# A change to a kernel

A Trainium2 kernel in raw Bass. Each change is traced through the code before it is run; then its result is given, and at the end why.

## The inputs

From the reference program:

~~~python
D_MODEL = 1024
BATCH = 1
SEQ = 256
DEPTH = 1
CONV_WIDTH = 512
CONV_KERNEL = 31
N_HEADS = 8
QK_NOPE_DIM = 64
QK_ROPE_DIM = 32
V_HEAD_DIM = 64
Q_LORA_RANK = 384
KV_LORA_RANK = 256
ROPE_THETA = 10000.0
Q_BLOCK = 128
QK_HEAD_DIM = QK_NOPE_DIM + QK_ROPE_DIM
MLA_WIDTH = N_HEADS * V_HEAD_DIM
D_FF = 2816
FFN_KERNEL = 3
N_BRANCHES = 2
NORM_EPS = 1e-6
IN_SPLITS = (2 * CONV_WIDTH, Q_LORA_RANK, KV_LORA_RANK, QK_ROPE_DIM, N_BRANCHES * D_MODEL)
D_IN = 2 * CONV_WIDTH + Q_LORA_RANK + KV_LORA_RANK + QK_ROPE_DIM + N_BRANCHES * D_MODEL
DEPTH_2 = 2
CHUNK = 64
RMS_EPS = 1e-6
POOL_WINDOWS = (2, 4, 8, 16)
N_POOL_GROUPS = len(POOL_WINDOWS)
POOL_WIDTH = D_MODEL // 2
POOL_GROUP = POOL_WIDTH // N_POOL_GROUPS
CONV_CH = D_MODEL // 2
CONV_K = 3
MIX_IN0 = POOL_WIDTH + 3 * CONV_CH
HEAD_DIM = 64
N_Q_HEADS = D_MODEL // HEAD_DIM
N_KV_HEADS = 2
Q_PER_KV = N_Q_HEADS // N_KV_HEADS
WINDOW = 128
WINDOW_CHUNKS = -(-WINDOW // CHUNK)
N_BUCKETS = 32
MAX_DISTANCE = 128
def setup_inputs(seed=0):
    out = dict(first_inputs(seed))
    for name, value in second_inputs(seed + 1).items():
        if name != "x":
            out[name + "_2"] = value
    return out
def setup_inputs(seed=0):
    import zlib
    import numpy as np
    out = dict(_drawn_inputs(seed))
    spreads = {}
    factors = {'conv_ln_b': 2.702,
     'q_norm_g': 8.0,
     'kv_norm_g': 3.246,
     'ev_norm_ffn_2': 3.09,
     'od_norm_mix_2': 3.952,
     'od_sinks_2': 64.0,
     'od_b_o_2': 10.242,
     'od_norm_ffn_2': 2.67,
     'final_norm_2': 23.222,
     'od_b_qkv_2': 3.76}
    for name, (base, spread) in spreads.items():
        noise = np.random.default_rng([zlib.crc32(name.encode()), seed]).standard_normal(out[name].shape)
        drawn = base * np.exp(spread * noise) if base else spread * noise
        out[name] = __import__('jax').numpy.asarray(drawn.astype(out[name].dtype))
    for name, factor in factors.items():
        out[name] = (out[name] * factor).astype(out[name].dtype)
    return out
~~~

## The kernel

This version passes the check below. Parts that the changes do not touch are left out, as marked.

~~~python
import concourse.bass as bass
from concourse import mybir
from contextlib import ExitStack
import numpy as np
P = 128
T = 256
D = 1024
KD = D // P
CW = 512
TAPS = 31
PADC = TAPS // 2
QR, KVR = 384, 256
# ... lines 13 to 23 left out
EPS = 1e-6
SCALE1 = float(96) ** -0.5
SCALE2 = float(64) ** -0.5
class Plan:
# ... lines 28 to 31 left out
        self.at = {}
# ... lines 33 to 36 left out
    def put(self, width, matrix, row, cols):
        if self.used + width > GW:
            self.fresh()
        off = self.used
        self.fill[-1].append((off, width, matrix, row, cols))
        self.used += width
# ... lines 43 to 47 left out
def spread(first, count, before=0, after=0):
    return [-1] * before + list(range(first, first + count)) + [-1] * after
def make_plan():
    p = Plan()
    at = p.at
# ... lines 53 to 58 left out
    rope0 = kv0 + KVR
# ... lines 60 to 63 left out
    for i in range(KVR // P):
# ... lines 65 to 77 left out
    for k in range(KVR // P):
        p.put(512, "w_ukv", k * P, values)
    at["v1"] = len(p.jobs)
    for t in range(2):
        p.jobs.append([(g, k * 512, k) for k in range(KVR // P)])
    head_jobs = {}
    def heads(a, b):
        p.fresh()
        for h in range(a, b):
# ... lines 87 to 89 left out
            p.tile("w_ukv", KVR // P, spread(h * P, 64, 0, 64))
# ... lines 91 to 102 left out
        at[name] = len(p.jobs)
        for i in range(ntiles):
            p.tile(matrix, ktiles, spread(i * P, P), whole)
    linear("mla_out", "w_mla_out", 4, KD)
# ... lines 107 to 131 left out
    for kv in range(2):
        p.tile("od_w_qkv_2", KD, spread(1024 + kv * 64, 64) * 2)
# ... lines 134 to 142 left out
AT = PLAN.at
# ... lines 144 to 146 left out
WHOLE = [0] + list(range(PLAN.jobs[AT["v1"]][0][0], PLAN.jobs[AT["mla_out"]][0][0]))
# ... lines 148 to 204 left out
SQ = {"x": 0, "q": 8, "kv": 11, "ln": 13, "h2": 17, "f": 25, "h4": 33, "od": 41}
STAT_OF = {SQ["h2"]: 1, SQ["f"]: 6, SQ["h4"]: 7, SQ["od"]: 8}
# ... lines 207 to 213 left out
def program(nc, wall, x_d, params_d, consts_d, pos_d, onehot_d, relb_d, poolw_d, recip_d, fgain_d,
# ... lines 215 to 217 left out
    MUL, ADD, SUB, MAX = ALU.mult, ALU.add, ALU.subtract, ALU.max
    ctx = ExitStack()
    with ctx:
        top = [(nc.sbuf_base + 63) // 64 * 64]
        def place(name, shape, dt, at=None):
# ... lines 223 to 241 left out
        rlat = place("rlat", [P, T], f32)
        rsq = place("rsq", [P, T], f32)
        ssum = place("ssum", [P, T], f32)
        var = place("var", [P, T], f32)
        par = place("par", [P, NPARAM], f32)
        con = place("con", [P, NCONST], f32)
        ones = place("ones", [P, P], f32)
# ... lines 249 to 349 left out
        bank = [psum[:, i, :] for i in range(8)]
        ident = con[:, CC["ident"]:CC["ident"] + P]
        before = con[:, CC["before"]:CC["before"] + P]
# ... lines 353 to 364 left out
        sq_done, stat_done, stat_read = sem("sq_done"), sem("stat_done"), sem("stat_read")
# ... lines 366 to 372 left out
        xg1_done, values_zeroed = sem("xg1_done"), sem("values_zeroed")
# ... lines 374 to 382 left out
        ang_ready, rope_sin, rope_ready = sem("ang_ready"), sem("rope_sin"), sem("rope_ready")
        ang_step = sem("ang_step")
# ... lines 385 to 470 left out
        def _(pool):
            pool.memset(ones[:], 1.0).then_inc(ones_set, 1)
            steps = [0]
            def add(dst, a, b, done):
                nc.gpsimd.tensor_tensor(dst, a, b, ADD).then_inc(done, 1)
            def sum_squares(first):
                for c in range(1, KD):
                    pool.wait_ge(sq_done, first + c + 1)
                    if c == 1:
                        if steps[0]:
                            pool.wait_ge(stat_done, STAT_OF[first])
                        add(ssum[:], sq[:, 0, :], sq[:, 1, :], pool_step)
                    else:
                        pool.wait_ge(pool_step, steps[0])
                        add(ssum[:], ssum[:], sq[:, c, :], summed if c == KD - 1 else pool_step)
                    steps[0] += c < KD - 1
            sum_squares(SQ["x"])
            turned_by = [0]
            def angle(ins):
                ins.then_inc(ang_step, 1)
                turned_by[0] += 1
                pool.wait_ge(ang_step, turned_by[0])
            po = nc.gpsimd
            a0, a1, a2 = ang[:, 0, :], ang[:, 1, :], ang[:, 2, :]
            pool.wait_ge(con_loaded, 32)
            angle(po.tensor_copy(a0, posi[:]))
            angle(po.tensor_scalar(a0, a0, con[:, CC["inv_freq"]:CC["inv_freq"] + 1], None, MUL))
            MAGIC = 12582912.0
            angle(po.tensor_scalar(a1, a0, float(1 / (2 * np.pi)), MAGIC, MUL, ADD))
            angle(po.tensor_scalar(a1, a1, MAGIC, None, SUB))
            two_pi = 2 * np.pi
            c1 = 6.28125
            c2 = float(np.float32(round((two_pi - c1) * 2 ** 22) / 2 ** 22))
            c3 = float(np.float32(two_pi - c1 - c2))
            for part in (c1, c2, c3):
                angle(po.tensor_scalar(a2, a1, -part, None, MUL))
                angle(po.tensor_tensor(a0, a2, a0, ADD))
            PI = 3.1415925
            angle(po.tensor_scalar(a1, a0, PI, -PI, ALU.min, MAX))
            po.tensor_scalar(a2, a1, 0.0, None, MAX)
            angle(po.tensor_scalar(a0, a1, 0.0, None, ALU.min))
            angle(po.tensor_tensor(a2, a2, a0, SUB))
            po.tensor_scalar(a2, a2, -1.0, float(np.pi / 2), MUL, ADD).then_inc(ang_ready, 1)
            pool.wait_ge(rope_sin, 2)
            pool.memset(tq[0:64, :], 1.0)
            angle(po.tensor_copy(cosb[:], ropet[:, 1, :]))
# ... lines 517 to 522 stand in the diff
            pool.dma_start(onehot[:], onehot_d).then_inc(table_loaded, 16)
            pool.dma_start(relb[:], relb_d).then_inc(table_loaded, 16)
            sum_squares(SQ["h2"])
            pool.memset(zeros[:], 0.0).then_inc(zeros_set, 1)
            pool.wait_ge(zeros_set, 1)
            pool.dma_start(rows_in[P:, :].rearrange("(b p) d -> p b d", p=P),
                           zeros[:].rearrange("p (a d) -> p a d", a=1).broadcast_to([P, 2 * NE + 1, D])
                           ).then_inc(rows_zeroed, 16)
            pool.dma_start(rows_out[(NE + 1) * P:, :].rearrange("(b p) d -> p b d", p=P),
                           zeros[:].rearrange("p (a d) -> p a d", a=1).broadcast_to([P, NE, D])
                           ).then_inc(rows_zeroed, 16)
            for i in range(2 * NF):
                pool.wait_ge(f_side, i + 1)
                add(facc[:, i // 2 % 2, i % 2, :], facc[:, i // 2 % 2, i % 2, :], fside[:, i // 2 % 2, i % 2, :], f_pool)
            pool.wait_ge(f_pool, 2 * NF)
            pool.wait_ge(rows_zeroed, 32)
            pool.dma_start(recip[:], recip_d).then_inc(late, 16)
            pool.dma_start(poolw[:], poolw_d).then_inc(late, 16)
            pool.wait_ge(table_out, 1)
            pool.dma_start(scratch.rearrange("q h r -> h q r"),
                           ttab[:].rearrange("h (a r) -> h a r", a=1).broadcast_to([NH2, P, 384])
                           ).then_inc(table_rep, 16)
            for c in range(KD):
                pool.wait_ge(sq2_done, c + 1)
                if c:
                    pool.wait_ge(sq_done, SQ["f"] + c + 1)
                    if c == 1:
                        pool.wait_ge(stat_done, STAT_OF[SQ["f"]])
                    else:
                        pool.wait_ge(pool_step, steps[0])
                    add(ssum[:], sq[:, 0, :] if c == 1 else ssum[:], sq[:, c, :], summed if c == KD - 1 else pool_step)
                    steps[0] += c < KD - 1
                if c == 0:
                    nc.gpsimd.tensor_copy(rlat[:], sq2[:, 0, :]).then_inc(summed2, 1)
                else:
                    pool.wait_ge(summed2, c)
                    add(rlat[:], rlat[:], sq2[:, c % 2, :], summed2)
# ... lines 560 to 571 left out
            for q in range(4):
                i = 3 - q
                pool.wait_ge(u_copied, q + 1)
                src, dst = pu[:, i, :], pa
                for step in range(i + 1):
                    sh = 1 << step
                    window(nc.gpsimd.tensor_tensor(dst[:, 16:PP], src[:, 16:PP], src[:, 16 - sh:PP - sh], ADD))
                    src, dst = dst, (pb_ if dst is pa else pa)
                window(nc.gpsimd.tensor_tensor(dst[:, 16:PP], src[:, 16:PP], recip[:, i, :], MUL))
                nc.gpsimd.tensor_tensor(pooled[:, i, :], dst[:, 16:PP], pu[:, i, 16:PP], SUB).then_inc(pooled_done, 1)
                pool.wait_ge(pooled_done, q + 1)
            for name in ("h4", "od"):
                sum_squares(SQ[name])
# ... lines 585 to 588 left out
            for first_head in (0, NH2 // 2):
                for part, first, cols, src in ((low, 0, slice(128, 320), 127), (high, 64, slice(192, KX), 127 + 64),
                                               (low, 0, slice(0, 64), 255), (high, 64, slice(0, 128), 255)):
                    width = cols.stop - cols.start
                    pool.dma_start(btab[part, first_head:first_head + NH2 // 2, cols],
                                   bass.AP(scratch.tensor, first * skew + src + first_head * 384,
                                           [[skew, 64], [384, NH2 // 2], [1, width]])
# ... lines 596 to 611 left out
            for t in range(2):
                for r, dst in enumerate((yrow1, yrow2)):
                    i = 2 * t + r
                    pool.indirect_dma_start(out=dst[:, t, :], out_offset=None, in_=rows_out,
# ... lines 616 to 618 left out
        def _(pe):
            stat = [0]
# ... lines 621 to 629 left out
            def piece(i, xh, xl, ready=None, moving=None):
# ... lines 631 to 634 left out
                for g, off, k in tiles:
                    once(lo_done, TURN[g] + 1)
                    if ready is not None:
                        once(*ready(k))
# ... lines 639 to 652 left out
            def job(n, xh, xl, ready=None, moving=None):
                while at_piece[0] < len(PIECES) and PIECES[at_piece[0]][0] == n:
                    piece(at_piece[0], xh, xl, ready, moving)
                    at_piece[0] += 1
            def whole_job(n, x, ready):
                if n >= 4:
                    wait_drained(pe, n - 4)
                for g, off, k in PLAN.jobs[n]:
                    once(w_loaded[g % NW], 16 * (g // NW + 1))
                    once(*ready(k))
                    mm = nc.tensor.matmul(jb(n), wraw[:, g % NW, off:off + P], x[:, k, :], start=(k == 0),
                                          stop=(k == PLAN.jobs[n][-1][2]))
                mm.then_inc(jobs_done, 1)
                at_piece[0] += 1
            def whole_values(t):
                n = AT["v1"] + t
                wait_drained(pe, n - 4)
                for g, off, k in PLAN.jobs[n]:
                    once(w_loaded[g % NW], 16 * (g // NW + 1))
                    once(lat_normed, 3 + k + 1)
                    mm = nc.tensor.matmul(bank[n % 4][:, :], lat[:, 3 + k, t * P:(t + 1) * P],
                                          wraw[:, g % NW, off:off + 512], start=(k == 0), stop=(k == 1))
                mm.then_inc(jobs_done, 1)
                at_piece[0] += 1
            def job_pair(n, xh, xl, ready):
                for last in (False, True):
                    for m in (n, n + 1):
                        if not last:
                            wait_drained(pe, m - 4)
                        for g, off, k in PLAN.jobs[m][KD - 1:] if last else PLAN.jobs[m][:KD - 1]:
                            once(lo_done, TURN[g] + 1)
                            once(*ready(k))
                            s = TURN[g] % NS
                            mm = three(jb(m), whi[:, s, off:off + P], wlo[:, s, off:off + P], xh[:, k, :], xl[:, k, :],
                                       k == 0, k == KD - 1)
# ... lines 688 to 699 stand in the diff
                sums([sq[:, c, :] for c in range(n)], lambda c: (sq_done, first + c + 1))
            def summed_squares(count):
                sums([ssum[:]], lambda c: (summed, count))
            pe.wait_ge(ones_set, 1)
            first = lambda k: (h_lo, k + 1)
            for n in range(2):
                whole_job(n, xg1, lambda k: (xg1_done, k + 1))
            summed_squares(1)
            for n in range(2, AT["latent"] + 5):
                job(n, ah, al, first)
            pe.wait_ge(con_loaded, 32)
            for n in range(5, 7):
                job(AT["latent"] + n, ah, al)
# ... lines 713 to 719 stand in the diff
                whole_values(t)
            def project(h):
                whole_job(HJ[h], lat, lambda k: (lat_normed, k + 1))
                whole_job(HJ[h] + 1, lat[:, 3:5, :], lambda k: (lat_normed, 3 + k + 1))
            def scores(h):
                wait_drained(pe, HJ[h] + 1)
                if h >= 2:
                    pe.wait_ge(exp_done, 2 * h - 2)
                for t in range(2):
                    mm = nc.tensor.matmul(bank[4 + 3 * (h % 2)][:, t * T:(t + 1) * T], qhd[:, h % 3, t * P:(t + 1) * P],
                                          khd[:, h % 3, :], start=True, stop=True)
                mm.then_inc(s_done, 1)
            def flip(h):
                pe.wait_ge(prob_done, 2 * h + 2)
                if h:
                    pe.wait_ge(pt_done, h)
                for kt in range(2):
                    for t in range(2):
                        mm = nc.tensor.transpose(bank[5][:, kt * T + t * P:kt * T + (t + 1) * P],
                                                 prob[:, h % 2, t, kt * P:(kt + 1) * P], ident)
                mm.then_inc(tr_done, 1)
            def weigh(p):
                pe.wait_ge(pt_done, 2 * p + 2)
                if p:
                    pe.wait_ge(o_lo, p)
                for a in range(2):
                    for kt in range(2):
                        mm = nc.tensor.matmul(bank[6][:, 0:T], vpad1[:, kt, (2 * p + a) * P:(2 * p + a + 1) * P],
                                              probT[:, a, kt, :], start=(a == 0 and kt == 0), stop=(a == 1 and kt == 1))
                mm.then_inc(pv_done, 1)
            def gate(j):
                whole_job(GJ[j], xg1, lambda k: (xg1_done, k + 1))
            for h in range(0, 3):
                project(h)
            scores(0); gate(5); scores(1); gate(6); flip(0); scores(2)
# ... lines 755 to 760 left out
            sums([acc[:, c, :] for c in range(4)], lambda c: (conv_step, 4 * TAPS))
            gate(13)
            squares(4, SQ["ln"])
            gate(14)
            gate(15)
            for i in range(KD):
                job(AT["mla_out"] + i, oh, ol, lambda k: (o_lo, k + 1))
# ... lines 768 to 780 left out
            pe.wait_ge(stat_read, stat[0])
            pe.wait_ge(summed, 3)
            nc.tensor.matmul(bank[7][:, 0:T], ones[:], ssum[:], start=True, stop=True)
            pe.wait_ge(summed2, KD)
            nc.tensor.matmul(bank[7][:, T:2 * T], ones[:], rlat[:], start=True, stop=True).then_inc(stat_done, 1)
            stat[0] += 1
# ... lines 787 to 789 left out
            def pool_mix(q):
                i = 3 - q
                pe.wait_ge(pooled_done, q + 1)
                if q == 3:
                    pe.wait_ge(stat_read, stat[0])
# ... lines 795 to 934 left out
            nc.tensor.matmul(count[:, 8:16], ones[:], selm[:, 0, :], start=False, stop=True)
            nc.tensor.matmul(count[:, 16:24], ones[:], selm[:, 0, :], start=True, stop=False)
            nc.tensor.matmul(count[:, 16:24], ones[:], selm[:, 1, :], start=False, stop=True).then_inc(slot_mm, 1)
# ... lines 938 to 1012 left out
        def _(act):
# ... lines 1014 to 1023 left out
            def split_to(g):
                while g_at[0] < GS and SPLITS[g_at[0]] <= g + 2:
                    split_hi()
            stats = [0]
            def std():
# ... lines 1029 to 1031 left out
                sc.activation(var[:], var[:], ACT.Sqrt).then_inc(std_done, 1)
            def operand_chunk(c, gain):
                sc.activation(ah[:, c, :], xres[:, c, :], ACT.Copy, scale=gain).then_inc(h_hi, 1)
                sc.activation(sq[:, c, :], xres[:, c, :], ACT.Square).then_inc(sq_done, 1)
            def last_granule(n):
                return PLAN.jobs[n][-1][0]
            def split_past(n):
                split_to(last_granule(n) + (RELEASE[last_granule(n)] == ("job", n + 1)))
# ... lines 1040 to 1043 left out
            split_to(-1)
# ... lines 1045 to 1053 left out
            for c in range(5):
# ... lines 1055 to 1057 left out
                sc.activation(sq[:, c, :], lat[:, c, :], ACT.Square).then_inc(sq_done, 1)
            split_to(last_granule(AT["latent"] + 6))
            std()
            split_to(last_granule(GJ[0]))
# ... lines 1062 to 1070 left out
                    if h >= 2:
                        act.wait_ge(tr_done, h - 1)
                    sc.activation(prob[:, h % 2, t, :], bank[4 + 3 * (h % 2)][:, t * T:(t + 1) * T], ACT.Exp,
                                  bias=st[:, h % 2, 2 + t:3 + t], scale=SCALE1, accum_out=st[:, h % 2, 4 + t:5 + t]
                                  ).then_inc(exp_done, 1)
            def turned(h):
                act.wait_ge(tr_done, h + 1)
                if h >= 2:
                    act.wait_ge(pv_done, h // 2)
                sc.activation(probT[:, h % 2, :, :].rearrange("p a b -> p (a b)"), bank[5][:, :], ACT.Copy
                              ).then_inc(pt_done, 1)
            def weighed(p):
                act.wait_ge(pv_done, p + 1)
                sc.activation(oh[:, p, :], bank[6][:, 0:T], ACT.Copy).then_inc(o_hi, 1)
            for j in range(5):
                gate(j)
            for t in range(2):
                n = AT["v1"] + t
                wait_job(act, n)
                act.wait_ge(values_zeroed, 1)
                src = bank[n % 4].rearrange("p (h c) -> p h c", h=4)
                dst = vpad1[:, t, :].rearrange("p (h c) -> p h c", h=4)
                sc.activation(dst[:, :, 0:64], src[:, :, 0:64], ACT.Copy)
                sc.activation(dst[:, :, 192:256], src[:, :, 64:128], ACT.Copy).then_inc(drained[n % 4], 1)
            softmax(0); softmax(1); turned(0); softmax(2); turned(1); softmax(3)
            weighed(0); turned(2); softmax(4); turned(3); softmax(5)
            weighed(1); turned(4); softmax(6); turned(5); softmax(7)
            weighed(2); turned(6); turned(7); weighed(3)
            first_mla = PLAN.jobs[AT["mla_out"]][0][0]
            split_to(first_mla - 2)
            for c in range(4):
                act.wait_ge(xc_done, c + 1)
                if c == 0:
                    act.wait_ge(pv_done, 4)
                sc.activation(sq[:, c, :], acc[:, c, :], ACT.Square).then_inc(sq_done, 1)
            split_to(first_mla - 1)
# ... lines 1107 to 1112 stand in the diff
                              scale=pcol("conv_ln_g", c)).then_inc(ln_silu, 1)
            wait_job(act, GJ[15])
            for c in range(4):
                act.wait_ge(ln_silu, c + 1)
# ... lines 1117 to 1123 stand in the diff
                act.wait_ge(m_sum, i + 1)
                sc.activation(mh[:, i, :], gates[:, i, :], ACT.Copy).then_inc(m_hi, 1)
            residual = [0]
            def take(phase, gain, second=None):
                for i in range(KD):
                    if i < KD - 1:
                        split_past(AT[phase] + i)
                    else:
                        split_to(last_granule(AT[phase] + i))
                    residual[0] += 1
                    act.wait_ge(x_new, residual[0])
                    operand_chunk(i, gain(i))
                    if second is not None:
                        if i >= 2:
                            act.wait_ge(summed2, i - 1)
                        sc.activation(sq2[:, i % 2, :], xres[:, i, :], ACT.Square, scale=pcol(second, i)).then_inc(sq2_done, 1)
                split_past(AT[phase] + KD - 1)
            take("w_out", lambda c: pcol("norm2_g", c))
            std()
            act.wait_ge(pads_set, 1)
            for i in range(NF + 2):
                if i < NF:
                    n = AT["up1"] + 2 * i
                    split_past(n + 1)
                    for a in range(2):
                        wait_drained(act, n + a)
                        if i >= 2:
                            act.wait_ge(f_prod, i - 1)
                        sc.activation(facc[:, i % 2, a, :], fpad[:, i % 2, a, 1:T + 1], ACT.Identity,
                                      scale=pcol("ffn_dw_w", (NF * 2) + a * NF + i),
                                      bias=pcol("ffn_dw_b", a * NF + i)).then_inc(f_tap, 1)
                        sc.activation(fside[:, i % 2, a, :], fpad[:, i % 2, a, 0:T], ACT.Copy,
                                      scale=pcol("ffn_dw_w", a * NF + i)).then_inc(f_side, 1)
                if 1 <= i <= NF:
                    act.wait_ge(f_acc, 2 * i - 1)
# ... lines 1159 to 1168 left out
            sc.activation(var[:], var[:], ACT.Sqrt).then_inc(rstd_sqrt, 1)
            for i in range(4):
                split_to(last_granule(AT["mix"] + 2 * i))
# ... lines 1172 to 1176 left out
            for q in range(4):
                split_to(last_granule(AT["mix"] + 8 + 2 * q))
# ... lines 1179 to 1198 left out
            sc.activation(rlat[:, 0:1], ident[:, 0:1], ACT.Exp)
            act.wait_ge(keys_zeroed, 1)
            for kv in range(2):
                n = AT["k2"] + kv
                split_past(n)
                wait_drained(act, n)
                for a in range(2):
                    h = slice(64 * a, 64 * a + 64)
                    sc.activation(k2[h, 2 * kv + a, :], kk[h, kv, :], ACT.Identity,
                                  bias=par[h, COL["bk"] + kv:COL["bk"] + kv + 1]).then_inc(key_biased, 1)
# ... lines 1209 to 1248 left out
            for i in range(KD):
                split_to(last_granule(AT["w_o"] + i))
# ... lines 1251 to 1326 left out
            act.wait_ge(flag_ready, 1)
            over = act.value_load(flag[0:1, 0:1])
            with act.If(over > 0):
                with act.Fori(NE, 2 * NE) as E:
                    expert(E)
                results(2 * NE)
            with act.Else():
                results(NE)
            for t in range(2):
                act.wait_ge(added, 2 * t + 2)
                sc.activation(junk[:] if t == 0 else outb[:, 1, :], xtm[:, t, :], ACT.Square,
                              accum_out=rs[:, 8 + t:9 + t]).then_inc(fin_sq, 1)
            act.wait_ge(fin_var, 1)
            sc.activation(rs[:, 12:14], rs[:, 10:12], ACT.Sqrt).then_inc(fin_std, 1)
        @block.vector
        def _(v):
            ve = nc.vector
            g_at = [0]
            chain = [0]
            stats = [0]
            stats_read = [0]
            def link(ins):
                ins.then_inc(vstep, 1)
                chain[0] += 1
                v.wait_ge(vstep, chain[0])
            def lo(dst, value, hi):
                return ve.tensor_tensor(dst, value, hi.bitcast(f32), SUB)
            def split_next():
                i = g_at[0]
                g_at[0] += 1
                v.wait_ge(hi_done, i + 1)
                lo(wlo[:, i % NS, :], wraw[:, SPLITS[i] % NW, :], whi[:, i % NS, :]).then_inc(lo_done, 1)
            def split_to(g):
                while g_at[0] < GS and SPLITS[g_at[0]] <= g + 2:
                    split_next()
            def last_granule(n):
# ... lines 1363 to 1374 stand in the diff
                link(ve.reciprocal(dst[:], var[:]))
            def normalise(n, dst, src, gain, first, scale, done):
                for c in range(n):
                    ve.scalar_tensor_tensor(dst(c), src(c), pcol(gain, first + c), scale[:], MUL, MUL).then_inc(done, 1)
            low_chunks = [0]
            def operand_low(c, gain):
                low_chunks[0] += 1
                v.wait_ge(h_hi, low_chunks[0])
                ve.scalar_tensor_tensor(al[:, c, :], xres[:, c, :], gain(c), ah[:, c, :].bitcast(f32), MUL, SUB
                                        ).then_inc(h_lo, 1)
            def lows(n, dst, value, hi, ready, done):
                for c in range(n):
                    v.wait_ge(ready[0], ready[1] + c + 1)
                    lo(dst[:, c, :], value(c), hi[:, c, :]).then_inc(done, 1)
            v.wait_ge(x_loaded, 16)
            v.wait_ge(par_loaded, 16)
            for c in range(KD):
                ve.tensor_scalar(xg1[:, c, :], xres[:, c, :], pcol("norm1_g", c), None, MUL).then_inc(xg1_done, 1)
            for c in range(KD):
                operand_low(c, lambda c: pcol("norm1_g", c))
            link(ve.tensor_tensor(gfg[:], par[:, COL["norm_f_g"]:COL["norm_f_g"] + KD],
                                  par[:, COL["ev_norm_mix_2"]:COL["ev_norm_mix_2"] + KD], MUL))
            link(ve.memset(u[:], 0.0))
            link(ve.tensor_scalar(nsk[:], par[:, COL["sinks"]:COL["sinks"] + NH2], -1.0, None, MUL))
            link(ve.tensor_tensor(rgain[:], par[:, COL["router"]:COL["router"] + KD * NE].rearrange("p (k e) -> p k e", k=KD),
                                  par[:, COL["od_norm_ffn_2"]:COL["od_norm_ffn_2"] + KD].rearrange("p (k a) -> p k a", a=1)
                                  .broadcast_to([P, KD, NE]), MUL))
            split_to(-1)
            inverse_std(D, rstd)
            conv_at = [0]
            def conv(count):
                for _ in range(count):
                    m = conv_at[0]
                    if m >= 4 * TAPS:
                        return
                    conv_at[0] += 1
                    pair, rest = divmod(m, 2 * TAPS)
                    tap, c = rest // 2, 2 * pair + rest % 2
                    if tap == 0:
                        v.wait_ge(glu_done, c + 1)
                        ve.tensor_scalar(acc[:, c, :], u[:, c, 0:T], pcol("conv_dw_w", c), pcol("conv_dw_b", c),
                                         MUL, ADD).then_inc(conv_step, 1)
                    else:
                        v.wait_ge(conv_step, m - 1)
                        ve.scalar_tensor_tensor(acc[:, c, :], u[:, c, tap:tap + T], pcol("conv_dw_w", 4 * tap + c),
                                                acc[:, c, :], MUL, ADD).then_inc(conv_step, 1)
            def drain(n, dst, scale=None):
                wait_job(v, n)
                ve.tensor_tensor(dst, jb(n), (rstd if scale is None else scale)[:], MUL).then_inc(drained[n % 4], 1)
            for i in range(4):
                split_to(i)
                drain(2 * i, u[:, i, PADC:PADC + T])
                drain(2 * i + 1, gsig[:, i, :])
                v.wait_ge(gate_sig, i + 1)
# ... lines 1429 to 1435 stand in the diff
                drain(n, lat[:, c, :])
                split_past(n)
                conv(2)
            v.wait_ge(rope_ready, 1)
            link(ve.tensor_tensor(cosb[:], cosb[:], rstd[:], MUL))
            link(ve.tensor_tensor(sinb[:], sinb[:], rstd[:], MUL))
            wait_job(v, AT["latent"] + 5)
            link(ve.tensor_tensor(kr[:], jb(AT["latent"] + 5), cosb[:], MUL))
            v.sem_inc(drained[(AT["latent"] + 5) % 4], 1)
            wait_job(v, AT["latent"] + 6)
            link(ve.tensor_tensor(sinb[:], jb(AT["latent"] + 6), sinb[:], MUL))
            v.sem_inc(drained[(AT["latent"] + 6) % 4], 1)
            link(ve.tensor_tensor(kr[:], kr[:], sinb[:], ADD))
            split_to(last_granule(AT["latent"] + 6))
            inverse_std(QR, rlat)
            normalise(3, lambda c: lat[:, c, :], lambda c: lat[:, c, :], "q_norm_g", 0, rlat, lat_normed)
            split_to(last_granule(GJ[0]))
            def gate(j):
                split_to(last_granule(GJ[j]))
                drain(GJ[j], gates[:, j, :])
                conv(3)
                split_past(GJ[j])
            def head_in(h):
                wait_job(v, HJ[h])
                if h >= 3:
                    v.wait_ge(s_done, h - 2)
                ve.tensor_tensor(qhd[:, h % 3, :], jb(HJ[h]), tq[:], MUL).then_inc(drained[HJ[h] % 4], 1)
                wait_job(v, HJ[h] + 1)
                ve.tensor_tensor(khd[:, h % 3, :], jb(HJ[h] + 1), kr[:], ADD).then_inc(drained[(HJ[h] + 1) % 4], 1)
            def maxima(h):
                v.wait_ge(s_done, h + 1)
                s_ = st[:, h % 2, :]
                ve.tensor_reduce(s_[:, 0:2], bank[4 + 3 * (h % 2)].rearrange("p (t k) -> p t k", t=2), AX.X, MAX
                                 ).then_inc(max_done, 1)
                v.wait_ge(max_done, h + 1)
                ve.tensor_scalar(s_[:, 2:4], s_[:, 0:2], -SCALE1, None, MUL).then_inc(neg_done, 1)
            def probabilities(h):
                v.wait_ge(exp_done, 2 * h + 2)
                s_ = st[:, h % 2, :]
                link(ve.reciprocal(s_[:, 8:10], s_[:, 4:6]))
                for t in range(2):
                    ve.tensor_scalar(prob[:, h % 2, t, :], prob[:, h % 2, t, :], s_[:, 8 + t:9 + t], None, MUL
                                     ).then_inc(prob_done, 1)
            def weighed(p):
# ... lines 1480 to 1486 stand in the diff
            def plain_gate(j):
                drain(GJ[j], gates[:, j, :])
            conv(8)
            for h in range(3):
                head_in(h); conv(3)
            maxima(0); conv(3); probabilities(0); conv(3); plain_gate(5)
            maxima(1); conv(3); probabilities(1); conv(3); plain_gate(6)
            maxima(2); conv(2); head_in(3); probabilities(2); conv(1); head_in(4); conv(2)
            maxima(3); conv(2); head_in(5); probabilities(3); conv(2); weighed(0); conv(5); plain_gate(7)
            conv(2); maxima(4); conv(3); probabilities(4); conv(3); plain_gate(8)
            conv(1); maxima(5); conv(2); head_in(6); probabilities(5); conv(2); weighed(1); conv(1); head_in(7)
            conv(2); maxima(6); conv(3); probabilities(6); conv(3); plain_gate(9)
            conv(1); maxima(7); conv(3); probabilities(7); conv(3); plain_gate(10)
            conv(2); weighed(2); conv(7); plain_gate(11)
            conv(4 * TAPS); plain_gate(12); weighed(3)
            stats_read[0] += 1
            v.wait_ge(stat_done, stats_read[0])
            for c in range(4):
                ve.scalar_tensor_tensor(acc[:, c, :], bank[7][:, 0:T], -1.0 / CW, acc[:, c, :], MUL, ADD
                                        ).then_inc(xc_done, 1)
            v.wait_ge(xc_done, 4)
            v.sem_inc(stat_read, 1)
            first_mla = PLAN.jobs[AT["mla_out"]][0][0]
            split_to(first_mla - 2)
            plain_gate(13)
            inverse_std(CW, rlat)
            for c in range(4):
                v.wait_ge(sq_done, SQ["ln"] + c + 1)
                ve.tensor_tensor(acc[:, c, :], acc[:, c, :], rlat[:], MUL).then_inc(xn_done, 1)
            split_to(first_mla - 1)
# ... lines 1517 to 1532 stand in the diff
                                        ).then_inc(drained[n % 4], 1)
                wait_drained(v, n)
                wait_drained(v, AT["mla_out"] + i)
                ve.tensor_tensor(gates[:, i, :], gates[:, i, :], gates[:, 8 + i, :], ADD).then_inc(m_sum, 1)
                if i:
                    v.wait_ge(m_hi, i)
                    lo(ml[:, i - 1, :], gates[:, i - 1, :], mh[:, i - 1, :]).then_inc(m_lo, 1)
            v.wait_ge(m_hi, KD)
            lo(ml[:, KD - 1, :], gates[:, KD - 1, :], mh[:, KD - 1, :]).then_inc(m_lo, 1)
            def residual(phase, gain=None, bias=None, ahead=None):
                for i in range(KD):
                    n = AT[phase] + i
                    split_to(last_granule(n))
                    if ahead is not None:
                        v.wait_ge(norm_done, i + 1)
                    wait_job(v, n)
                    if bias is None:
                        ve.tensor_tensor(xres[:, i, :], jb(n), xres[:, i, :], ADD).then_inc(x_new, 1)
                    else:
                        ve.scalar_tensor_tensor(xres[:, i, :], jb(n), pcol(bias, i), xres[:, i, :], ADD, ADD
                                                ).then_inc(x_new, 1)
                    if i and gain is not None:
                        operand_low(i - 1, gain)
                    if ahead is not None and i % 2 == 0 and i + 2 < KD:
                        ahead(i // 2 + 1)
                    if i < KD - 1:
                        split_past(n)
                if gain is not None:
                    operand_low(KD - 1, gain)
                split_past(AT[phase] + KD - 1)
            residual("w_out", lambda c: pcol("norm2_g", c))
            link(ve.memset(fpad[:], 0.0))
            v.sem_inc(pads_set, 1)
            inverse_std(D, rstd)
            def ffn_low(i, base):
                v.wait_ge(f_hi, base + i + 1)
                lo(fl[:, i, :], fprod[:, i % 2, :], fh[:, i, :]).then_inc(f_lo, 1)
            for i in range(NF + 3):
# ... lines 1571 to 1576 left out
                if i < NF:
                    n = AT["up1"] + 2 * i
                    split_to(last_granule(n))
                    for a in range(2):
                        drain(n + a, fpad[:, i % 2, a, 1:T + 1])
                if 1 <= i <= NF:
                    for a in range(2):
                        v.wait_ge(f_pool, 2 * i - 1 + a)
                        ve.scalar_tensor_tensor(facc[:, (i - 1) % 2, a, :], fpad[:, (i - 1) % 2, a, 2:2 + T],
                                                pcol("ffn_dw_w", 4 * NF + a * NF + i - 1), facc[:, (i - 1) % 2, a, :],
                                                MUL, ADD).then_inc(f_acc, 1)
# ... lines 1588 to 1592 left out
            split_to(last_granule(AT["mix"]))
            stats_read[0] += 1
            v.wait_ge(stat_done, stats_read[0])
            link(ve.tensor_scalar(var[:], bank[7][:, 0:T], EPS / D, EPS * EPS, MUL, ADD))
            link(ve.scalar_tensor_tensor(rsq[:], bank[7][:, T:2 * T], 1.0 / D, var[:], MUL, ADD))
            ve.reciprocal(rsq[:], rsq[:]).then_inc(rsq_done, 1)
            v.wait_ge(rsq_done, 1)
            def normalise_two(i):
                for c in (2 * i, 2 * i + 1):
                    ve.scalar_tensor_tensor(xres[:, c, :], xres[:, c, :], pcol("norm_f_g", c), rlat[:], MUL, MUL
                                            ).then_inc(norm_done, 1)
            def mid_norm():
                ve.tensor_scalar(var[:], bank[7][:, 0:T], 1.0 / D, EPS, MUL, ADD).then_inc(var2_done, 1)
                v.wait_ge(var2_done, 1)
                v.sem_inc(stat_read, 1)
            def mixer_conv(i):
# ... lines 1609 to 1612 left out
                for tap in (1, 2):
                    link(ve.scalar_tensor_tensor(zc[:, i, :], z[:, i, tap:tap + T], pcol("ev_conv_w_2", 4 * tap + i),
                                                 zc[:, i, :], MUL, ADD))
# ... lines 1616 to 1618 left out
            for i in range(4):
# ... lines 1620 to 1622 left out
                split_to(last_granule(n))
# ... lines 1624 to 1637 left out
            for q in range(4):
# ... lines 1639 to 1648 left out
                split_to(last_granule(n))
# ... lines 1650 to 1655 left out
                if q == 1:
                    v.wait_ge(rstd_sqrt, 2)
                    link(ve.reciprocal(rlat[:], var[:]))
# ... lines 1659 to 1663 left out
            inverse_std(D, rstd)
            for i in range(NF):
                n = AT["up2"] + 2 * i
                split_to(last_granule(n))
# ... lines 1668 to 1680 left out
            inverse_std(D, rstd)
            for i in range(3):
                n = AT["k2"] + i
                split_to(last_granule(n))
# ... lines 1685 to 1691 left out
            def values():
                v.wait_ge(keys_zeroed, 2)
                v.wait_ge(values_turned, 1)
                for a in range(2):
                    dst = v2[:, :, :].rearrange("p t (kv c) -> p t kv c", kv=2)[:, :, :, 192 * a:192 * a + 64]
                    ve.tensor_copy(dst, bank[7][:, 0:T].rearrange("p (t kv j) -> p t kv j", t=2, kv=2))
            def before_exp(p):
# ... lines 1699 to 1702 left out
                ve.scalar_tensor_tensor(s2[:, p % 2, :, :], psum[:, 4:6, 0:KX], SCALE2, btab[:, 2 * p:2 * p + 2, :], MUL, ADD
# ... lines 1704 to 1713 left out
                ve.tensor_tensor(s_[:, 12:16].rearrange("p (a t) -> p a t", a=2), sinks, neg, ADD).then_inc(neg_done, 1)
            def after_exp(p):
                s_ = st[:, p % 2, :]
                v.wait_ge(exp_done, 2 * NH1 + 5 * p + 5)
                link(ve.tensor_tensor(s_[:, 8:12], s_[:, 8:12], s_[:, 12:16], ADD))
# ... lines 1719 to 1766 left out
            for i in range(KD):
                n = AT["w_o"] + i
                split_to(last_granule(n))
                wait_job(v, n)
                ve.scalar_tensor_tensor(xres[:, i, :], jb(n), pcol("od_b_o_2", i), xres[:, i, :], ADD, ADD
# ... lines 1772 to 1784 left out
            link(ve.tensor_tensor(cmp1[:], cmp1[:], cmp2[:], ADD))
            link(ve.tensor_reduce(rank[:], cmp1[:], AX.X, ADD))
# ... lines 1787 to 1789 left out
            link(ve.tensor_tensor(rs[:, 12:14], rs[:, 8:10], rs[:, 10:12], ADD))
            ve.tensor_scalar(rs[:, 12:14], rs[:, 12:14], 1.0 / D, EPS, MUL, ADD).then_inc(tok_var, 1)
# ... lines 1792 to 1794 left out
            link(ve.tensor_tensor(row[:], counts, first_row.rearrange("p (t e) -> p t e", t=2), ADD))
            link(ve.tensor_tensor(row[:], row[:], spill[:], ADD))
            link(ve.tensor_tensor(row[:], row[:], selm[:], MUL))
            ve.tensor_reduce(rsum[:], row[:], AX.X, ADD)
# ... lines 1799 to 1823 left out
            link(ve.tensor_reduce(rs[:, 4:6], ex[:], AX.X, ADD))
            link(ve.reciprocal(rs[:, 6:8], rs[:, 4:6]))
            link(ve.tensor_tensor(comb[:], ex[:], rs[:, 6:8].rearrange("p (t a) -> p t a", a=1).broadcast_to([P, 2, NE]), MUL))
            for r in range(2):
                link(ve.tensor_tensor(ex[:], row[:], rr[:, :, r:r + 1].broadcast_to([P, 2, NE]), ALU.is_equal))
                link(ve.tensor_tensor(ex[:], ex[:], comb[:], MUL))
                link(ve.tensor_reduce(wrow[:, 2 * r:2 * r + 2], ex[:], AX.X, ADD))
# ... lines 1831 to 1869 left out
            for t in range(2):
                for r, src in enumerate((yrow1, yrow2)):
# ... lines 1872 to 1874 left out
                    ve.scalar_tensor_tensor(xtm[:, t, :], src[:, t, :], wrow[:, 2 * r + t:2 * r + t + 1], xtm[:, t, :],
                                            MUL, ADD).then_inc(added, 1)
            v.wait_ge(fin_sq, 2)
            ve.tensor_scalar(rs[:, 10:12], rs[:, 8:10], 1.0 / D, EPS, MUL, ADD).then_inc(fin_var, 1)
# ... lines 1879 to 1885 left out
def pack_weights(w):
    wall = np.zeros((GD + NE * BODY + 2, P, GW), np.float32)
    for g, fill in enumerate(PLAN.fill):
        for off, width, name, row, cols in fill:
# ... lines 1890 to 1907 left out
def pack_params(a):
    bqkv = a["od_b_qkv_2"][0]
    bk = np.stack([bqkv[1024 + kv * 64:1088 + kv * 64] for kv in (0, 0, 1, 1)])
# ... lines 1911 to 1969 left out
~~~

## The check

Each version is built for the chip and then run in the instruction-level simulator with its race detector on. The run must end, and the outputs must be finite and agree with the reference within bounds. A version can fail by a data race, a semaphore race, a deadlock, NaN or inf, wrong values, a read of memory that it has not written, or a refusal by the build. The simulator fills memory that was never written with NaN and refuses most reads of bytes that still belong to an earlier tile. The race detector takes semaphore waits and drains, with what follows from them, as order. Queue order serves between TensorE's matmuls and transposes, except in the row-tile case below; on another engine it does not order a compute instruction's write after an earlier compute instruction's read, whatever the distance. It also counts as data races, when nothing orders them, two engines on one PSUM bank and 32-partition quadrant, reads included; two matmuls from different row tiles of one tiling mode into one bank and quadrant; and two Pool instructions in which different Q7 cores both read or both write the same 16 partitions, the cores being counted from each operand's start partition. A wait on an engine's compute instruction covers its earlier compute instructions. Most reads of SBUF or PSUM bytes last written under another tensor's name are refused, padding included.

## Change 1, to the kernel above

~~~diff
--- before.py
+++ after.py
@@ -517,6 +517,7 @@
             angle(po.tensor_scalar(sinb[:], ropet[:, 0, :], con[:, CC["sign"]:CC["sign"] + 1], None, MUL))
             po.tensor_copy(tq[64:96, :], cosb[64:96, :])
             po.tensor_copy(tq[96:128, :], sinb[96:128, :]).then_inc(rope_ready, 1)
+            pool.wait_ge(rope_ready, 1)
             pool.wait_ge(stat_done, 3)
             pool.memset(vpad1[:], 0.0).then_inc(values_zeroed, 1)
             pool.wait_ge(m_sum, KD)
@@ -688,12 +689,12 @@
                         if last:
                             mm.then_inc(jobs_done, 1)
                 at_piece[0] += 2
-            def sums(chunks, ready):
-                if stat[0]:
+            def sums(chunks, ready, b=7):
+                if stat[0] and b == 7:
                     pe.wait_ge(stat_read, stat[0])
                 for c, chunk in enumerate(chunks):
                     pe.wait_ge(*ready(c))
-                    mm = nc.tensor.matmul(bank[7][:, 0:T], ones[:], chunk, start=(c == 0), stop=(c == len(chunks) - 1))
+                    mm = nc.tensor.matmul(bank[b][:, 0:T], ones[:], chunk, start=(c == 0), stop=(c == len(chunks) - 1))
                 mm.then_inc(stat_done, 1)
                 stat[0] += 1
             def squares(n, first):
@@ -713,7 +714,7 @@
             squares(3, SQ["q"])
             job(GJ[0], ah, al)
             squares_kv = [sq[:, 3 + c, :] for c in range(2)]
-            sums(squares_kv, lambda c: (sq_done, SQ["kv"] + c + 1))
+            sums(squares_kv, lambda c: (sq_done, SQ["kv"] + c + 1), 6)
             for j in range(1, 5):
                 job(GJ[j], ah, al)
             for t in range(2):
@@ -1107,6 +1108,7 @@
             std()
             for j in range(5, 13):
                 gate(j)
+            split_to(last_granule(AT["mla_out"]))
             for c in range(4):
                 act.wait_ge(xn_done, c + 1)
                 sc.activation(acc[:, c, :], acc[:, c, :], ACT.Silu, bias=pcol("conv_ln_b", c),
@@ -1117,7 +1119,6 @@
                 sc.activation(lnh[:, c, :], acc[:, c, :], ACT.Copy).then_inc(ln_hi, 1)
             for j in range(13, 16):
                 gate(j)
-            split_to(last_granule(AT["mla_out"]))
             split_to(last_granule(AT["mla_out"] + 4))
             for i in range(KD):
                 split_to(last_granule(AT["conv_out"] + i))
@@ -1363,12 +1364,12 @@
                 return PLAN.jobs[n][-1][0]
             def split_past(n):
                 split_to(last_granule(n) + (RELEASE[last_granule(n)] == ("job", n + 1)))
-            def inverse_std(width, dst):
+            def inverse_std(width, dst, b=7):
                 s = stats[0]
                 stats[0] += 1
                 stats_read[0] += 1
                 v.wait_ge(stat_done, stats_read[0])
-                link(ve.tensor_scalar(var[:], bank[7][:, 0:T], 1.0 / width, EPS, MUL, ADD))
+                link(ve.tensor_scalar(var[:], bank[b][:, 0:T], 1.0 / width, EPS, MUL, ADD))
                 v.sem_inc(var_done, 1)
                 v.sem_inc(stat_read, 1)
                 v.wait_ge(std_done, s + 1)
@@ -1429,7 +1430,7 @@
                 wait_drained(v, 2 * i)
                 ve.tensor_tensor(u[:, i, PADC:PADC + T], u[:, i, PADC:PADC + T], gsig[:, i, :], MUL).then_inc(glu_done, 1)
                 split_past(2 * i + 1)
-                conv(5 if i == 1 else 8 if i > 1 else 0)
+                conv((0, 5, 8, 5)[i])
             for c in range(5):
                 n = AT["latent"] + c
                 split_to(last_granule(n))
@@ -1480,7 +1481,7 @@
                 v.wait_ge(o_hi, p + 1)
                 lo(ol[:, p, :], bank[6][:, 0:T], oh[:, p, :]).then_inc(o_lo, 1)
             gate(0)
-            inverse_std(KVR, rlat)
+            inverse_std(KVR, rlat, 6)
             normalise(2, lambda c: lat[:, 3 + c, :], lambda c: lat[:, 3 + c, :], "kv_norm_g", 0, rlat, lat_normed)
             for j in range(1, 5):
                 gate(j)
@@ -1517,16 +1518,17 @@
             plain_gate(14)
             plain_gate(15)
             lows(4, lnl, lambda c: acc[:, c, :], lnh, (ln_hi, 0), ln_lo)
-            split_to(last_granule(AT["mla_out"]))
             for i in range(KD):
                 n = AT["mla_out"] + i
-                split_to(last_granule(n))
+                if i % 4 == 1:
+                    split_to(last_granule(n))
                 wait_job(v, n)
                 v.wait_ge(gates_sig, 8 + i + 1)
                 ve.tensor_tensor(gates[:, 8 + i, :], jb(n), gates[:, 8 + i, :], MUL).then_inc(drained[n % 4], 1)
             for i in range(KD):
                 n = AT["conv_out"] + i
-                split_to(last_granule(n))
+                if i % 4 == 1:
+                    split_to(last_granule(n))
                 wait_job(v, n)
                 v.wait_ge(gates_sig, i + 1)
                 ve.scalar_tensor_tensor(gates[:, i, :], jb(n), pcol("b_conv_out", i), gates[:, i, :], ADD, MUL
~~~

### Trace

1. The hunks, in order.
- Pool: adds `pool.wait_ge(rope_ready, 1)` after the two `tq` copies. It touches `rope_ready` only.
- PE `sums`: new argument `b`. The `stat_read` wait is skipped when `b != 7`, and the output goes to `bank[b][:, 0:T]`.
- PE: the kv statistic goes to bank 6.
- ACT: `split_to(last_granule(AT["mla_out"]))` is added before the Silu loop.
- ACT: the same call is removed after gates 13 to 15. Both touch `whi`, `hi_done`, `wraw` slots.
- DVE `inverse_std`: new argument `b`, reads `bank[b]`.
- DVE: `conv` counts in the GLU loop change from 0, 5, 8, 8 to 0, 5, 8, 5 (`conv_step`, `glu_done`, `acc`).
- DVE: `inverse_std(KVR, rlat, 6)`.
- DVE: the `split_to` before the mla loop is removed, and the splits in the mla_out and conv_out loops run only at i = 1 and 5 (`lo_done`, `wlo`).

2. The Pool wait. `rope_ready` is raised once, by the Pool copy just above it, so the wait for 1 is always met. It only adds order before the `vpad1` memset.

3. The statistic counters, run by hand. PE `stat[0]` goes: x (0 to 1), q (1 to 2), kv (2 to 3), ln mean (3 to 4), ln squares (4 to 5). `STAT_OF[SQ["f"]] = 6` agrees with h2 as the sixth. DVE raises `stat_read` in the same order: 1 after x, 2 after q, 3 after kv. The dropped wait is the one in front of the kv matmuls, `stat_read >= 2`. In the passing code it held the kv matmuls until DVE had read the q statistic, and DVE reads that only after `v.wait_ge(stat_done, 2)`.

4. Is bank 6 safe for the data? `bank[6][:, 0:T]` is 256 fp32 columns, inside one bank, with `start` on c = 0 and `stop` on c = 1. No printed line uses bank 6 earlier; jobs use `n % 4`. The next writer is `weigh(0)`, behind `pt_done >= 2`. That follows `tr_done`, `prob_done`, and DVE's `probabilities`, which come after the `link` on the bank 6 read. `project` also waits on `lat_normed` up to 5, raised after that `link`. The overwrite is ordered after the read. The next bank 7 writer among the sums, the ln mean, waits `stat_read >= 3`, which covers the q read. `scores(1)` writes bank `4 + 3 = 7` after `project`, so it is behind `lat_normed` as well. The PSUM accesses are ordered.

5. What is left ordering the third increment of `stat_done`? PE now runs `squares(3, SQ["q"])` (`stat_done` to 2), `job(GJ[0], ah, al)`, then the kv matmuls, which wait only on `sq_done >= 12` and `>= 13`. ACT raises those in the `for c in range(5)` Square loop, before its `std()` for q. DVE's order is `split_to(last_granule(AT["latent"] + 6))`, `inverse_std(QR, rlat)` with `wait_ge(stat_done, 2)`, `normalise`, `split_to(last_granule(GJ[0]))`. The question is whether `job(GJ[0])` needs something DVE does after its wait for 2.
- Bank release: the job four places earlier. If GJ[0] follows latent+6, that is latent+3, drained in the latent loop before the wait.
- Weights: `once(lo_done, TURN[g] + 1)`. `split_to(g)` splits every granule `<= g + 2`, so the call before `inverse_std` already reaches two granules past latent+6. The layout of GJ[0] is left out. With tiles of 8 × 128 columns it is likely to fall inside those two granules.

So the printed lines give no edge from DVE's `wait_ge(stat_done, 2)` to the increment to 3. `job(GJ[0])` and the kv matmuls can finish while DVE is still on the rope products (`rope_ready`, `cosb`, `sinb`, `kr`).

6. Can different increments meet that wait? Every increment of `stat_done` printed is on a TensorE matmul. The Trainium skill, page "PSUM — Partial Sum Buffer", states that matmuls start and complete in program order, and that an increment attached to the matmul fires on its completion. The value therefore reaches 2 first on the last q matmul on every schedule. If DVE arrives at value 3, `>= 2` still implies the q sum is complete, and the q sum in bank 7 has not been overwritten. The wait for 3 in `inverse_std(KVR, rlat, 6)` is met first by the kv matmul only; the fourth increment waits on `stat_read >= 3`. The suspicion of step 5 closes on that order: the counter runs ahead but each threshold has one owner.

7. Pool's `wait_ge(stat_done, 3)` before `memset(vpad1)`. It used to imply DVE's q read and all DVE work before it: the rope products on `cosb`, `sinb`, `kr`. It now implies the PE reads of `sq` chunks 0 to 4, the ACT squares and the latent drains, but no longer the rope products. The placement of `vpad1` is left out. If it shares bytes with `sq`, the wait for 3 still covers the PE reads. The Pool-side order that the old chain carried (DVE waited on `rope_ready` before its q read) is restored by the new wait, which covers the copies into `tq` and the reads of `ropet`, `cosb`, `sinb`. An overlap with bytes DVE uses in the rope products cannot be formed from the printed lines; `tq` and `kr` are live in `head_in` while `vpad1` is live, so they are not shared. `cosb` and `sinb` remain an open risk.

8. `var` and `rlat`. The kv write of `var` follows `link(ve.reciprocal(dst, var))` of q, which followed `std_done`. The write of `rlat` follows `gate(0)`, whose `conv(3)` waits on `conv_step >= m - 1`, an instruction issued after the q `normalise` or covering it. With m starting at 18 + 10 = 28, the third call (m = 30) waits for 29, the increment of m = 28, issued after `normalise`. That wait orders the write.

9. The conv counts. After the GLU loop m = 18 instead of 21. For m < 62 the channels are 0 and 1, with `glu_done` 1 and 2 raised at i = 0 and 1. Channels 2 and 3 start at m = 62, long after `glu_done = 4`. `conv(4 * TAPS)` finishes whatever is left, so `conv_step` ends at 124, the value PE waits for.

10. The DVE splits. Let g0 be the first mla granule. `split_to(first_mla - 1)` reaches g0 + 1 before the loop. mla job 0 has 4 tiles and needs its first granule, covered when a job spans at most two granules. At i = 1 the call reaches two past job 1's last granule; ACT's own call at `mla_out + 4` suggests four jobs share a granule, so jobs 1 to 4 lie within one more. i = 5 then reaches conv_out job 4, and the conv loop repeats the pattern. `GW` is left out. Each split now comes after `wait_job` of the earlier job, which frees slots rather than blocking them.

11. The ACT split moved ahead of Silu reaches g0 + 2. `split_hi` is left out. It would need slot `TURN % NS` released by a PE job before the Silu; split granules before g0 belong to jobs up to GJ[4], since the later ones are in `WHOLE`. The raw load of g0 + 2 needs a `wraw` slot from gates up to 10; these need no Silu, as `lows` comes after them. No cycle shows.

12. Weighing. The data paths through banks 6 and 7 are ordered, and `stat_done` thresholds are met by one increment each. The open places are the unseen alias under `vpad1` and the unseen split depth. The riskiest new access is the Pool memset of `vpad1`, closed by `pool.wait_ge(rope_ready, 1)` with `stat_done >= 3`; the bank 6 read is closed by `v.wait_ge(stat_done, stats_read[0])`. The forecast is a pass.

Verdict before the run: it passes the check (chance of passing: 66 in 100).

### Result

The version passed the check. It also gave the right result on a Trainium2 chip.

## Why change 1 passed

A near version failed with a data race:

~~~text
RaceCondition: Serialization hazard (Pool instruction with Q7 core 0 writing SBUF partitions 64-79 then Pool instruction with Q7 core 4 writing SBUF partitions 64-79): the earlier instruction is Pool instruction #32 and engine Pool is only synchronized with Pool instructions through #31 when the current instruction issues; two Q7 cores both reading, or both writing, the same 16 SBUF partitions at the same time can corrupt data and hang the Pool engine (seen on trn2 hardware). Make the Pool engine wait for the earlier instruction's completion before it issues the current one.
Earlier instruction:
[cut]
~~~

From that version to this one:

~~~diff
--- before.py
+++ after.py
@@ -518,4 +518,5 @@
             po.tensor_copy(tq[64:96, :], cosb[64:96, :])
             po.tensor_copy(tq[96:128, :], sinb[96:128, :]).then_inc(rope_ready, 1)
+            pool.wait_ge(rope_ready, 1)
             pool.wait_ge(stat_done, 3)
             pool.memset(vpad1[:], 0.0).then_inc(values_zeroed, 1)
~~~

The fragile place is on the Pool queue: `pool.memset(vpad1[:], 0.0)` follows the two partial copies into `tq`. The message states the rule: two Pool instructions in which different Q7 cores both write the same 16 partitions need a wait. It speaks of partitions, not bytes. Cores count from the operand's start partition, so `po.tensor_copy(tq[64:96, :], cosb[64:96, :])` puts core 0 on partitions 64-79, likely instruction #32. A write from partition 0 puts core 4 there, likely the memset, the next Pool write from partition 0 in the code.

In the first kernel `pool.wait_ge(stat_done, 3)` protected this pair. The kv matmuls waited on `stat_read >= 2`, which DVE raises after `v.wait_ge(rope_ready, 1)`. With `b == 6` that wait is skipped, so `stat_done >= 3` no longer implies that the copies are complete.

`pool.wait_ge(rope_ready, 1)` restores the order. The increment sits on the second copy and covers the first. The near version lacks only this line and raced.

The Trainium skill, page "GPSIMD Engine Reference", states that consecutive Pool instructions are no barrier between cores. The near version on a chip: not run.

The trace in hindsight. Step 7 decided it: it saw that dropping the `stat_read` wait broke the chain through `rope_ready` and that the new Pool wait restores it. It framed the danger as shared bytes under `vpad1`; the message shows a Q7 core conflict on partitions, which the trace never named.

Step 8's count holds: `conv(2)` five times after 18 gives m = 28, tap 14 of the first pair, and the third call (m = 30) waits for 29, the increment of m = 28. 

Steps 5, 7, 10 and 11 rested on left-out lines. The pass settles the `cosb`/`sinb` overlap and the split depth for this run.

To carry over. When a change drops a wait, list what downstream waits implied through it. On Pool, check that a full-width write after a write starting at a higher partition still has a wait on the earlier instruction, even when the tensors differ.
